# A change to a kernel

A Trainium2 kernel in raw Bass. Each change is traced through the code before it is run; then its result is given, and at the end why.

## The inputs

From the reference program:

~~~python
D_MODEL = 1024
BATCH = 1
SEQ = 128
DEPTH = 2
DEC_BATCH = 1
DEC_SEQ = 128
PAST_LEN = 128
GRID_W = 64
HEAD_DIM = 64
N_MOD = 6
RMS_EPS = 1e-6
N_ATTN_LAYERS = (DEPTH + 1) // 2
N_REC_LAYERS = DEPTH // 2
A_HEADS = D_MODEL // (2 * HEAD_DIM)
A_KV_HEADS = A_HEADS // 4
WINDOW = 128
ROPE_BASE = 10000.0
QBLK = 128
B_HEADS = D_MODEL // (2 * HEAD_DIM)
NA_ROWS = 8
NA_COLS = 16
C_DIM = D_MODEL // 2
C_SHORT = 3
C_EMB = 33
C_FFN = 64
HYENA_MIN_DECAY = math.log(1e-2) / 1.5
HYENA_MAX_DECAY = math.log(1e-2) / 0.3
D_KDIM = 128
D_VDIM = 128
D_HEADS = (D_MODEL // 2) // D_VDIM
D_CHUNK = 32
N_EXPERTS = 64
TOP_K = 8
D_EXPERT = 256
D_SHARED = 256
ROUTE_SCALE = 2.5
MOE_BLK = 128
A_Q = A_HEADS * HEAD_DIM
A_KV = A_KV_HEADS * HEAD_DIM
B_W = B_HEADS * HEAD_DIM
ATTN_SPLITS = (A_Q, A_KV, A_KV, B_W, B_W, B_W)
ATTN_IN = A_Q + 2 * A_KV + 3 * B_W
D_KTOT = D_HEADS * D_KDIM
D_VTOT = D_HEADS * D_VDIM
REC_SPLITS = (3 * C_DIM, D_KTOT, D_KTOT, D_KTOT, D_VTOT, D_VTOT)
~~~

The reference program's inputs, by name, type and shape:

~~~text
x_prompt: float32 [1, 128, 1024]
x_sample: float32 [1, 128, 1024]
cache_a_k: float32 [1, 1, 128, 2, 64]
cache_a_v: float32 [1, 1, 128, 2, 64]
cache_b_k: float32 [1, 1, 128, 8, 64]
cache_b_v: float32 [1, 1, 128, 8, 64]
state_d_fwd: float32 [1, 1, 4, 128, 128]
state_d_bwd: float32 [1, 1, 4, 128, 128]
c: float32 [1, 1024]
c_ctx: float32 [1024]
w_ada: float32 [2, 1024, 6144]
b_ada: float32 [2, 6144]
norm_mix: float32 [2, 1024]
norm_ffn: float32 [2, 1024]
w_in_attn: float32 [1, 1024, 2304]
w_out_attn: float32 [1, 1024, 1024]
sink_a: float32 [1, 8]
rpb_b: float32 [1, 8, 15, 31]
w_in_rec: float32 [1, 1024, 4096]
w_out_rec: float32 [1, 1024, 1024]
conv_w: float32 [1, 3, 1536]
conv_b: float32 [1, 1536]
filt_w1: float32 [1, 33, 64]
filt_b1: float32 [1, 64]
filt_w2: float32 [1, 64, 64]
filt_b2: float32 [1, 64]
filt_w3: float32 [1, 64, 64]
filt_b3: float32 [1, 64]
filt_freq: float32 [1, 64]
filt_w4: float32 [1, 64, 1024]
d_skip: float32 [1, 512]
lb_fwd: float32 [2, 512]
lb_bwd: float32 [2, 512]
norm_d: float32 [1, 128]
w_router: float32 [2, 1024, 64]
router_bias: float32 [2, 64]
w_gate: float32 [2, 64, 1024, 256]
w_up: float32 [2, 64, 1024, 256]
w_down: float32 [2, 64, 256, 1024]
ws_gate: float32 [2, 1024, 256]
ws_up: float32 [2, 1024, 256]
ws_down: float32 [2, 256, 1024]
final_norm: float32 [1024]
~~~

## The kernel

This version passes the check below. Parts that the changes do not touch are left out, as marked.

~~~python
from contextlib import ExitStack
import math
import numpy as np
import concourse.bass as bass
from concourse import mybir
F32 = mybir.dt.float32
BF16 = mybir.dt.bfloat16
I32 = mybir.dt.int32
U8 = mybir.dt.uint8
U32 = mybir.dt.uint32
ALU = mybir.AluOpType
ACT = mybir.ActivationFunctionType
AX = mybir.AxisListType.X
P = 128
D = 1024
KC = D // P
G = 2
NT = 4
ROWS = P // NT
N_MOD = 6
N_ADA = N_MOD * D // 512
EPS = 1e-6
NE, FE = 64, 256
HD = 64
ATTN_IN, REC_IN = 2304, 4096
QA, KA, VA, QB, KB, VB = 0, 512, 640, 768, 1280, 1792
CQ, CF, CI, CG = 1536, 2048, 3072, 3584
GRID_W, NA_COLS = 64, 16
NHD = 4
# ... lines 30 to 34 left out
BIG = 1e30
# ... lines 36 to 41 left out
def constants():
# ... lines 43 to 73 left out
    lo, hi = math.log(1e-2) / 1.5, math.log(1e-2) / 0.3
# ... lines 75 to 100 left out
def trunk_kernel(nc, A, out, place):
    stages = []
    PRE = [("ada", 0), ("ada", 1), ("mod", 0), ("ada", 2), ("ada", 3), ("mod", 1)]
    MID = [("filt", 0), ("in", 0), ("ada", 4), ("ada", 5)] + [("gate", i) for i in range(4)]
# ... lines 105 to 121 left out
        return 2 if kind in ("mod", "in") else 1
    stages += [((kind, i, 0), size(kind)) for kind, i in PRE] + [("hTmix0", 4)]
    stages += [((kind, i, 0), size(kind)) for kind, i in MID] + [("qkT", 9)]
    stages += [((kind, i, 1), size(kind)) for kind, i in ATT]
# ... lines 126 to 134 stand in the diff
                stages += [(f"glaO{g}", 1)]
                if g == 0:
                    stages += [("tailE", 2), ("tailS", 2)]
        stages += [(f"oT{l}", 4), (f"outA{l}", 3), (f"hA{l}", 2), (f"outB{l}", 1)]
        stages += [(("route", 0, l), 1), (f"hB{l}", 2), (("route", 1, l), 1), (f"rsum{l}", 2), (f"tok{l}", 4), (f"pos{l}", 1)]
    J, n_jobs = {}, 0
    for name, n in stages:
# ... lines 142 to 147 stand in the diff
    with ctx:
        def sb(name, shape, dt=F32):
            return ctx.enter_context(nc.sbuf_tensor(name, shape, dt))
        def sem(name):
            return ctx.enter_context(nc.semaphore(name))
# ... lines 153 to 156 left out
        xn = sb("xn", [P, G, D])
        hT = sb("hT", [P, KC, G * P])
# ... lines 159 to 161 left out
        proj = big[:, 12288:20480].rearrange("p (g n) -> p g n", g=G)
        wk = big[:, 20480:32768]
# ... lines 164 to 187 left out
        banks = [ctx.enter_context(nc.psum_tensor(f"bank{i}", [P, 512], F32)) for i in range(8)]
        def cs(name, a=0, n=None):
            lo, hi = place[name]
# ... lines 191 to 214 left out
        hfil = wk[:, 1792:2816].rearrange("p (a n) -> p a n", a=2)
        hdif = wk[:, 2816:3328]
        fw1 = wk[0:33, 3328:3392]
        fw2, fw3 = wk[0:64, 3392:3456], wk[0:64, 3456:3520]
# ... lines 219 to 225 stand in the diff
        ob = wk[:, 10752:11264].rearrange("p (h t) -> p h t", h=NHD)
        S0 = wk[:, 11264:12288].rearrange("p (r h v) -> p r h v", r=2, h=NHD)
        QK = hT[:, :, :].rearrange("p (b a h) t -> p b a (h t)", b=2, a=2)
        gu_slot = [big[:, k * 4096:(k + 1) * 4096].rearrange("p (a c f) -> p a c f", a=2, c=KC) for k in range(U)]
# ... lines 230 to 239 left out
        split = xn
        prod = xn[:, 1, 0:2 * NX * NE].rearrange("p (r g e) -> p r g e", r=NX, g=G)
        rem = xn[:, 0, :]
# ... lines 243 to 247 left out
        mm_done = sem("mm_done")
        ev_done = sem("ev_done")
# ... lines 250 to 281 left out
        y1_ready, r_ready, y2_ready, ysp_ready = sem("y1_ready"), sem("r_ready"), sem("y2_ready"), sem("ysp_ready")
        c_done, acc_read = sem("c_done"), sem("acc_read")
        flag_ready, res_ready, sh_step = sem("flag_ready"), sem("res_ready"), sem("sh_step")
        OV = [{k: sem(f"over{l}_{k}") for k in ("in", "gu", "sg", "step", "h", "y", "add")} for l in range(2)]
# ... lines 286 to 294 stand in the diff
            v = w.rearrange("(p c) n -> p c n", c=KC)
            return [v[:, :, i:min(i + 512, n)] for i in range(0, n, 512)]
        w_cols = {("ada", l): cols(A["w_ada"][l], N_MOD * D) for l in range(2)}
        w_cols |= {("in", 0): cols(A["w_in_attn"][0], ATTN_IN), ("in", 1): cols(A["w_in_rec"][0], REC_IN),
                   ("out", 0): cols(A["w_out_attn"][0], D), ("out", 1): cols(A["w_out_rec"][0], D)}
        sequence = [(kind, 0, i) for kind, i in PRE + MID if kind in ("ada", "in")]
# ... lines 301 to 313 stand in the diff
            return wring[:, n % 3, :].rearrange("p (c n) -> p c n", c=KC)[:, :, 0:order[n].shape[2]]
        def tile_ready(eng, n):
            eng.wait_ge(wt_in[n % 3], 16 * (n // 3 + 1))
        MB = [[banks[(J[f"pos{l}"] + 1 + i) % 8] for i in range(8)] for l in range(2)]
# ... lines 318 to 324 left out
        def fill(pe, j):
            if j >= 8:
                pe.wait_ge(ev_done, j - 7)
            return banks[j % 8]
        def take(eng, j):
            eng.wait_ge(mm_done, j + 1)
            if j:
                eng.wait_ge(ev_done, j)
            return banks[j % 8]
        def drained(eng, j):
            eng.wait_ge(ev_done, j + 1)
        def decayed(eng, lev, which, parts):
# ... lines 337 to 339 left out
            dst = QK[:, lev % 2, which, :].rearrange("p (h t) -> p h t", h=NHD)
            for src, r, k in parts:
                ins = eng.tensor_tensor(par(dst, k), par(glaT[:, src], k), par(E[:, r, :, lev - 1, :], k), ALU.mult)
# ... lines 343 to 345 left out
        def _(sp):
            sp.dma_start(cvec[:, 0, :], A["c_ctx"].rearrange("(p c) -> p c", c=KC)).then_inc(cvec_in, 16)
            sp.dma_start(cvec[:, 1, :], A["c"].rearrange("a (p c) -> (a p) c", c=KC)).then_inc(cvec_in, 16)
            def load_tiles(a, b, early=()):
                for n in range(a, b):
                    if n >= 3 and n - 3 not in early:
                        sp.wait_ge(mm_done, tile_job[n - 3] + 1)
                    sp.dma_start(slot(n), order[n]).then_inc(wt_in[n % 3], 16)
# ... lines 354 to 367 left out
            for l in range(2):
                load_tiles(T["in", 1, 3] if l else 0, T["out", l, 1] + 1)
                sp.wait_ge(mm_done, tile_job[T["out", l, 1]] + 1)
# ... lines 371 to 408 left out
        def _(pool):
# ... lines 410 to 439 left out
            drained(pool, J["in", 4, 0] + 1)
            for o, lo, n in (("new_a_k", KA, 128), ("new_a_v", VA, 128), ("new_b_k", KB, 512), ("new_b_v", VB, 512)):
                pool.dma_start(out[o][0, 0].rearrange("t h d -> t (h d)"), proj[:, 0, lo:lo + n]).then_inc(kv_out, 16)
            pool.wait_ge(x_ready, 1)
            pool.dma_start(wr[:, :, :], A["w_router"][1].rearrange("(p c) e -> p c e", c=KC)).then_inc(wr_in, 16)
            pool.dma_start(lb0[:, 0:512], row(A["lb_fwd"][0], 512)).then_inc(gla_in, 16)
            pool.dma_start(lb0[:, 512:1024], row(A["lb_bwd"][0], 512)).then_inc(gla_in, 16)
            pool.dma_start(lb1[:, 0:512], row(A["lb_fwd"][1], 512)).then_inc(gla_in, 16)
            pool.dma_start(lb1[:, 512:1024], row(A["lb_bwd"][1], 512)).then_inc(gla_in, 16)
            for i in range(3):
# ... lines 450 to 459 stand in the diff
                        to, of = (lo + 1, lo) if d == 0 else (lo, lo + 1)
                        pool.dma_start(shf[to:to + k, s, d, :], proj[of:of + k, g, c0:c0 + 512]).then_inc(shf_in[s], 16)
                    n += 1
            pool.wait_ge(q_ready, 2)
# ... lines 464 to 469 stand in the diff
                    if lev >= 3:
                        pool.wait_ge(mm_done, J["S", g, lev - 2] + 1)
                    decayed(pool, lev, 1, ((1, 0, 0), (2, 1, 1))).then_inc(k_ready, 1)
            keys(0)
            for r, o in enumerate(("new_d_fwd", "new_d_bwd")):
                drained(pool, J["tailS"] + r)
# ... lines 476 to 488 left out
        def _(pe):
            def turn_group(j0, v, g):
                for half in range(2):
# ... lines 492 to 494 left out
                    mm.then_inc(mm_done, 1)
            def transposes(stage, src, ready):
                for g in range(G):
                    ready(g)
                    turn_group(J[stage] + 2 * g, src, g)
            def project_out(l):
                drained(pe, J[f"oT{l}"] + 3)
                for k, (half, g) in enumerate(OUT):
                    if k == 3:
                        pe.wait_ge(xn_ready, 4 * l + 3)
                        turn_group(J[f"hA{l}"], xn, 0)
                    tile_ready(pe, T["out", l, half])
                    bk = fill(pe, OJ[l][k])
                    for c in range(KC):
                        mm = pe.matmul(bk[:, :], hT[:, c, g * P:(g + 1) * P], slot(T["out", l, half])[:, c, :],
                                       start=(c == 0), stop=(c == KC - 1))
                    mm.then_inc(mm_done, 1)
            def project_tile(j, n):
                tile_ready(pe, n)
                w = slot(n)
                for g in range(G):
                    bk = fill(pe, j + g)
                    for c in range(KC):
# ... lines 518 to 527 stand in the diff
                w = slot(T["ada", l, i])
                for c in range(KC):
                    q = c % NT
                    pe.matmul(bk[ROWS * q:ROWS * (q + 1), :], cT[:, c, :], w[:, c, :], start=(c < NT), stop=(c >= KC - NT and q > 0))
                pe.wait_ge(bada_in, 16)
                pe.wait_ge(cst0_in, 16)
                pe.matmul(bk[0:ROWS, :], cs("dup", 2 * (N_ADA * l + i), ROWS), bias24, start=False, stop=True).then_inc(mm_done, 1)
            def ada_mod(i, l):
                v = (0, 1, 3, 4)[i]
                drained(pe, J["ada", 2 * v + 1, l])
                rows_v = ab[v % 2].rearrange("p (k c) -> p c k", c=KC)
                for h in range(2):
                    bk = fill(pe, J["mod", i, l] + h)
                    for c in range(4):
                        mm = pe.transpose(bk[:, c * P:(c + 1) * P], rows_v[:, 4 * h + c, :], ident)
                    mm.then_inc(mm_done, 1)
            def ada_gate(i):
                v, half, g = (2, 5)[i // 4], i // 2 % 2, i % 2
                bk = fill(pe, J["gate", i, 0])
                pe.wait_ge(cst_in, 16)
                drained(pe, J["ada", 2 * v + half, 0])
                pe.matmul(bk[:, :], cs("spread", g * P, P), ab[v % 2][:, half * 512:half * 512 + 512],
                          start=True, stop=True).then_inc(mm_done, 1)
            def ada_keep(i):
                v = (2, 5)[i]
                drained(pe, J["ada", 2 * v + 1, 1])
# ... lines 554 to 557 left out
                mm.then_inc(mm_done, 1)
            def kept_gates():
                pe.wait_ge(selg_ready, 1)
                for i in range(8):
                    pe.matmul(fill(pe, J["gate", i, 1])[:, :], selg[:, i, :], gsave[:, :], start=True, stop=True).then_inc(mm_done, 1)
            def bias_rows(i):
                pe.wait_ge(att_in, 16 * 20)
                pe.matmul(fill(pe, J["nab", i, 0])[:, :], cs("flip"), nab_in[:, 4 * i:4 * i + 4, :].rearrange("p h k -> p (h k)"),
                          start=True, stop=True).then_inc(mm_done, 1)
            def filter_job(kind, i):
# ... lines 568 to 582 left out
                mm.then_inc(mm_done, 1)
            def before_attention():
# ... lines 585 to 590 left out
                transposes("hTmix0", xn, lambda g: pe.wait_ge(xn_ready, g + 1))
                for kind, i in MID:
                    if kind == "in":
                        drained(pe, J["hTmix0"] + 3)
# ... lines 595 to 605 left out
            def attention():
                def tr(j, srcs):
# ... lines 608 to 610 left out
                    mm.then_inc(mm_done, 1)
                def b_blocks(src):
                    return [src[:, i * P:(i + 1) * P] for i in range(4)]
                drained(pe, J["in", 4, 0] + 1)
# ... lines 615 to 624 left out
                drained(pe, J["qkT"] + 8)
                for kind, u in ATT:
# ... lines 627 to 638 left out
                    lo = 64 * half
                    for i in range(n):
                        b = b0 + i
                        if kind == "s":
# ... lines 643 to 650 left out
                            for q, k, off in parts:
                                mm = pe.matmul(bk[:, i * w + off:i * w + off + P], qkT[lo:lo + 64, q, :],
                                               qkT[lo:lo + 64, k, :], start=True, stop=True)
                        elif kind == "t":
                            if i == 0:
                                drained(pe, AJ["s", u])
                                for q in range(4):
                                    mm = pe.transpose(bk[:, q * P:(q + 1) * P], pbuf[:, u % 2, q * P:(q + 1) * P], ident)
                        else:
                            if i == 0:
                                drained(pe, AJ["t", u])
                            h = 4 * half + b if is_a else 2 * b + half
                            own = (proj[:, g, VA + half * HD:VA + (half + 1) * HD] if is_a
                                   else proj[:, g, VB + h * HD:VB + (h + 1) * HD])
                            kv = half if is_a else h
                            vs = [own] if g == 0 else [(cv_a if is_a else cv_b)[:, kv * HD:(kv + 1) * HD], own]
                            for m, v in enumerate(vs):
                                c = (i * len(vs) + m) * P
# ... lines 669 to 686 stand in the diff
                pe.wait_ge(q_ready, g + 1)
                pe.wait_ge(lf_ready, g + 1)
                for i, lo in enumerate((CQ, 0, 512)):
                    bk = fill(pe, J[f"glaT{g}"] + i)
                    for h in range(NHD):
                        mm = pe.transpose(bk[:, h * P:(h + 1) * P], pr[:, lo + h * P:lo + (h + 1) * P], ident)
                    mm.then_inc(mm_done, 1)
                def decays(n):
                    i, r, h = n // 8, n // 4 % 2, n % 4
                    bk = fill(pe, J["E", g, n])
                    lo = CF + r * 512 + h * P
                    pe.matmul(bk[:, :], pr[:, lo:lo + P], cs("expo", r * 1024 + i * 512, 512),
# ... lines 699 to 704 stand in the diff
                        pe.wait_ge(k_ready, 7 * g + lev)
                    bk = fill(pe, J["S", g, lev])
                    for h in range(NHD):
                        c = slice(h * P, (h + 1) * P)
# ... lines 709 to 713 left out
                    mm.then_inc(mm_done, 1)
# ... lines 715 to 717 left out
                drained(pe, J["S", g, 7])
# ... lines 719 to 721 left out
                bk = fill(pe, J[f"glaO{g}"])
                for h in range(NHD):
                    c = slice(h * P, (h + 1) * P)
# ... lines 725 to 728 left out
                mm.then_inc(mm_done, 1)
                if g == 0:
                    for r in range(2):
                        pe.matmul(fill(pe, J["tailE"] + r)[:, :], cs("tail", r * P, P), pr[:, CF + r * 512:CF + r * 512 + 512],
                                  start=True, stop=True).then_inc(mm_done, 1)
                    for r in range(2):
# ... lines 735 to 739 left out
                        mm.then_inc(mm_done, 1)
            def route(g, l):
                drained(pe, (J[f"hA{l}"], J[f"hB{l}"])[g] + 1)
# ... lines 743 to 747 left out
                mm.then_inc(mm_done, 1)
            def route_sums(l):
                for g in range(G):
                    drained(pe, J["route", g, l])
                    bk = fill(pe, J[f"rsum{l}"] + g)
                    pe.matmul(bk[:, 0:NE], lt[:, g, :], cs("pair"), start=True, stop=True).then_inc(mm_done, 1)
            def tokens(l):
                for g in range(G):
                    for half in range(2):
# ... lines 757 to 759 left out
                        mm.then_inc(mm_done, 1)
            def positions(l):
# ... lines 762 to 768 left out
                pe.matmul(bk[:, 2 * NE:3 * NE], ones, sel[:, 1, :], start=False, stop=True).then_inc(mm_done, 1)
# ... lines 770 to 783 left out
            def shared_gate_up(l):
                drained(pe, J[f"rsum{l}"] + 1)
# ... lines 786 to 789 left out
            def shared_down(l):
                pe.wait_ge(sh_h, l + 1)
                pe.wait_ge(d_in[l][0], 16)
                pe.wait_ge(ev_done, J[f"pos{l}"] + 1)
                dense_down(d_slot[0], ACC[l], sh_y, False)
            def experts(l):
# ... lines 796 to 874 left out
                with pe.If(pe.value_load(flagi[0:1, 0:1], min_val=0, max_val=1) > 0):
                    pe.wait_ge(acc_read, l + 1)
                    with pe.Fori(0, NE) as e:
# ... lines 878 to 882 left out
                        pe.wait_ge(ov["add"], 4 * e)
                        dense_down(d_slot[0], ACC[l], ov["y"], True)
            for l in range(2):
                if l == 0:
                    before_attention()
                    attention()
                    ready = lambda g: drained(pe, AJ["v", NU - 1])
# ... lines 890 to 897 stand in the diff
                transposes(f"oT{l}", xn, ready)
                project_out(l)
                route(0, l)
                pe.wait_ge(xn_ready, 4 * l + 4)
                turn_group(J[f"hB{l}"], xn, 1)
# ... lines 903 to 909 left out
        def _(act):
            steps = [0]
            def link(ins):
                steps[0] += 1
                ins.then_inc(act_step, 1)
                act.wait_ge(act_step, steps[0])
            def sumsq(n):
# ... lines 917 to 925 left out
                dst = fin[:, g, :] if n >= 8 else xn[:, g, :]
                if n in (2, 6):
                    act.wait_ge(mm_done, J[f"oT{n // 4}"] + 4)
                elif n in (4, 5):
                    act.wait_ge(mm_done, J["hB0"] + 2)
                act.activation(dst, x[:, g, :], ACT.Square, accum_out=st[:, 2 * g:2 * g + 1]).then_inc(ssq_ready, 1)
# ... lines 932 to 941 left out
            def to_hT(j0, l, which, g):
# ... lines 943 to 947 left out
                a.then_inc(ev_done, 1)
            def copy_job(j, dst, n=512):
                bk = take(act, j)
                act.activation(dst, bk[:, 0:n], ACT.Copy).then_inc(ev_done, 1)
            def oT(l):
                for g in range(G):
                    for half in range(2):
                        j = J[f"oT{l}"] + 2 * g + half
                        bk = take(act, j)
                        act.activation(hT[:, 4 * half:4 * half + 4, g * P:(g + 1) * P],
                                       bk[:, :].rearrange("p (c t) -> p c t", c=4), ACT.Copy).then_inc(ev_done, 1)
            def softmaxes():
                for kind, u in ATT:
                    if kind == "ada":
                        copy_job(J["ada", u, 1], ab[u // 2 % 2][:, u % 2 * 512:u % 2 * 512 + 512])
                    if kind == "keep":
                        bk = take(act, J["keep", u, 1])
                        r = slice(2 * ROWS * u, 2 * ROWS * (u + 1))
                        act.activation(gsave[r, :], bk[r, :], ACT.Copy).then_inc(ev_done, 1)
# ... lines 967 to 971 left out
                    bk = take(act, AJ["s", u])
                    if u >= 2:
                        act.wait_ge(mm_done, AJ["t", u - 2] + 1)
# ... lines 975 to 978 left out
                    if not is_a:
                        a.then_inc(ev_done, 1)
                    if is_a:
                        act.activation(s[:, 4, 0:n], s[:, 3, 0:n], ACT.Exp).then_inc(ev_done, 1)
            def lower_bounds():
# ... lines 984 to 1002 stand in the diff
                act.wait_ge(q_ready, 2)
                for n in range(16):
                    i, r, h = n // 8, n // 4 % 2, n % 4
# ... lines 1006 to 1011 stand in the diff
                        act.activation(QK[:, 1, r, :], bk[:, :], ACT.Exp).then_inc(ev_done, 1)
                    for r in range(2):
                        copy_job(J["tailS"] + r, QK[:, 0, r, :])
                act.wait_ge(oss_ready, g + 1)
                act.activation(st[:, 8 + 4 * g:12 + 4 * g], st[:, 16 + 4 * g:20 + 4 * g], ACT.Sqrt).then_inc(oms_ready, 1)
            def route(g, l):
                bk = take(act, J["route", g, l])
                act.activation(lt[:, g, :], bk[:, 0:P], ACT.Copy).then_inc(ev_done, 1)
            def route_sums(l):
                for g in range(G):
                    bk = take(act, J[f"rsum{l}"] + g)
                    if l:
                        act.wait_ge(tok_ready, 4)
                    act.activation(rt[:, g, 0, :], bk[:, 0:NE], ACT.Sigmoid).then_inc(ev_done, 1)
            def tokens(l):
                for n in range(4):
                    act.wait_ge(mm_done, J[f"tok{l}"] + n + 1)
                    bk = banks[(J[f"tok{l}"] + n) % 8]
                    act.activation(xb[:, n // 2, 0, 4 * (n % 2):4 * (n % 2) + 4, :].rearrange("p c t -> p (c t)"), bk[:, :],
                                   ACT.Copy).then_inc(split_ready, 1)
            def dense_sigmoid(s, bk):
                act.activation(sgd, bk[:, :], ACT.Sigmoid).then_inc(s, 1)
            def experts(l):
# ... lines 1035 to 1041 left out
                def sig(p):
                    after(act, gu_done, base + p + 1)
                    act.activation(sgs, gub[:, 0:256], ACT.Sigmoid).then_inc(sg_ready, 1)
                def top_parts(p):
                    after(act, sl_ready, base + p + 1)
                    for half in range(2):
                        after(act, y_filled, 2 * (base + p) + half + 1)
                        act.activation(ysp[:, 0, half * 512:(half + 1) * 512], yb[half][:, :], ACT.Copy,
                                       scale=sl[:, 1:2]).then_inc(y1_ready, 1)
# ... lines 1051 to 1077 left out
            act.activation(csg[:, :, :], cvec[:, :, :], ACT.Sigmoid).then_inc(c_sig, 1)
            for l in range(2):
# ... lines 1080 to 1083 left out
                if l == 0:
                    for kind, i in MID:
# ... lines 1086 to 1088 left out
                        elif kind == "spec":
                            copy_job(J["spec", i, 0], spec[:, i, :])
                        elif kind == "in" and i == 0:
                            for g in range(G):
                                bk = take(act, J["in", 0, 0] + g)
                                act.activation(proj[:, g, 0:512].rearrange("p (h k d) -> p k h d", k=2, d=HD),
                                               bk[:, :].rearrange("p (k h d) -> p k h d", k=2, d=HD), ACT.Copy).then_inc(ev_done, 1)
                        elif kind == "in":
                            n = 512 if i < 4 else 256
                            for g in range(G):
                                copy_job(J["in", i, 0] + g, proj[:, g, i * 512:i * 512 + n], n)
                    softmaxes()
# ... lines 1101 to 1109 stand in the diff
                oT(l)
                sumsq(4 * l + 2)
                sumsq_half(l, 0)
                to_hT(J[f"hA{l}"], l, 1, 0)
# ... lines 1114 to 1116 left out
                act.activation(st[:, 15:16], cvec[:, 0, 0:1], ACT.Sigmoid)
# ... lines 1118 to 1125 left out
        def _(dve):
            steps = [0]
            def link(ins):
                steps[0] += 1
                ins.then_inc(dve_step, 1)
                dve.wait_ge(dve_step, steps[0])
            def norm(n):
# ... lines 1133 to 1135 left out
                if n in (3, 7):
                    dve.scalar_tensor_tensor(out=s, in0=s, scalar=1.0 / D, in1=st[:, 14:15], op0=ALU.mult, op1=ALU.add).then_inc(ms_ready, 1)
                else:
                    dve.tensor_scalar(s, s, 1.0 / D, EPS, ALU.mult, ALU.add).then_inc(ms_ready, 1)
                dve.wait_ge(rt_ready, n + 1)
                link(dve.reciprocal(st[:, 4 + g:5 + g], st[:, 2 * g + 1:2 * g + 2]))
                if n < 8:
                    dve.tensor_scalar(xn[:, g, :], x[:, g, :], st[:, 4 + g:5 + g], None, ALU.mult).then_inc(xn_ready, 1)
# ... lines 1144 to 1147 left out
            def to_hT(j, l, which, g):
                dve.wait_ge(mm_done, j + 1)
                bk = banks[j % 8]
                for i in range(4):
                    c = 4 + i
                    if i == 3:
                        dve.wait_ge(ev_done, j)
                    ins = dve.tensor_scalar(hT[:, c, g * P:(g + 1) * P], bk[:, i * P:(i + 1) * P], mod[:, l, 2 * which + 1, c, g:g + 1],
                                            mod[:, l, 2 * which, c, g:g + 1], ALU.mult, ALU.add)
                ins.then_inc(ev_done, 1)
            def ada_tile(i):
                bk = take(dve, J["ada", i, 0])
                dve.tensor_copy(ab[i // 2 % 2][:, i % 2 * 512:i % 2 * 512 + 512], bk[:, :]).then_inc(ev_done, 1)
            def ada_gate(i, l):
                bk = take(dve, J["gate", i, l])
                half, g = i // 2 % 2, i % 2
                dve.tensor_copy(gates[:, g, i // 4, half * 512:(half + 1) * 512], bk[:, :]).then_inc(ev_done, 1)
            def ada_mod(i, l):
                j = J["mod", i, l]
                for h in range(2):
                    bk = take(dve, j + h)
                    src = bk[:, :].rearrange("p (c q r) -> p c r q", c=4, q=NT)[:, :, 0:G, :]
                    dve.tensor_reduce(mod[:, l, i, 4 * h:4 * h + 4, :], src, AX, ALU.add).then_inc(ev_done, 1)
                if i % 2:
                    drained(dve, j + 1)
# ... lines 1173 to 1177 left out
                    dve.sem_inc(mod_ready, 1)
# ... lines 1179 to 1209 left out
            def filter_layer(i):
# ... lines 1211 to 1213 left out
                dve.tensor_scalar(a, bk[0:64, 0:P], fsm[:, i:i + 1], fsm[:, 3:4], ALU.add, ALU.mult).then_inc(ev_done, 1)
                drained(dve, j)
# ... lines 1216 to 1220 left out
            def filter_taps(i):
# ... lines 1222 to 1225 left out
                dve.tensor_tensor(hfil[:, i, :], bk[:, :], cs("window"), ALU.mult).then_inc(ev_done, 1)
                if i == 0:
                    return
                drained(dve, j)
# ... lines 1230 to 1233 left out
            def bias_rows(i):
                bk = take(dve, J["nab", i, 0])
                dve.tensor_tensor(nab[:, 4 * i:4 * i + 4, :], bk[:, :].rearrange("p (h k) -> p h k", h=4),
                                  cs("namask").unsqueeze(1).to_broadcast([P, 4, P]), ALU.add).then_inc(ev_done, 1)
# ... lines 1238 to 1251 left out
            def attention():
# ... lines 1253 to 1279 left out
                def values(u):
                    g, is_a, half, b0, n = UNITS[u]
                    bk = take(dve, AJ["v", u])
                    dst = xn[:, g, 0:512].rearrange("p (k b d) -> p k b d", k=2, d=HD)[:, half, b0:b0 + n, :] if is_a else \
# ... lines 1284 to 1299 left out
            def add_out(l):
                drained(dve, J["gate", 7, l])
                for k, (half, g) in enumerate(OUT):
# ... lines 1303 to 1309 left out
                    ins = dve.tensor_tensor(x[:, g, c], x[:, g, c], tmp, ALU.add)
# ... lines 1311 to 1322 left out
            def top8(l):
# ... lines 1324 to 1326 left out
                for g in range(G):
                    ins = dve.max(out=best[:, g, :], in_=bi[:, g, :])
                link(ins)
                for g in range(G):
                    ins = dve.match_replace(out=sel[:, g, :], in_to_replace=best[:, g, :], in_values=bi[:, g, :], imm_value=-BIG)
# ... lines 1332 to 1338 left out
                for g in range(G):
                    ins = dve.tensor_scalar(gx[:, g, 0:NE], gx[:, g, 0:NE], st[:, 12 + g:13 + g], 2.5, ALU.mult, ALU.mult)
# ... lines 1341 to 1379 left out
            def tokens(l):
                for n in range(4):
# ... lines 1382 to 1386 left out
                    dve.tensor_tensor(rem, bk[:, :], part[0], ALU.subtract).then_inc(ev_done, 1)
                    drained(dve, J[f"tok{l}"] + n)
# ... lines 1389 to 1396 left out
            def experts(l):
# ... lines 1398 to 1411 left out
                def turned(p):
# ... lines 1413 to 1415 left out
                    for q in range(2):
                        r = slice(CAP * q, CAP * (q + 1))
                        a = 256 + 4 * q
                        ins = dve.tensor_scalar(sl[r, 1:2], tb[r, a + 1:a + 2], tb[r, a + 2:a + 3], tb[r, a + 3:a + 4], ALU.add, ALU.add)
                    ins.then_inc(sl_ready, 1)
                def low_parts(p):
# ... lines 1422 to 1427 left out
                    for half in range(2):
                        h = slice(half * 512, (half + 1) * 512)
                        after(dve, y2_ready, 2 * (base + p) + half + 1)
                        ins = dve.tensor_tensor(ysp[:, 2, h], rem[:, h], ysp[:, 1, h], ALU.subtract)
                    ins.then_inc(ysp_ready, 1)
# ... lines 1433 to 1458 left out
                for g in range(G):
                    for half in range(2):
                        h = slice(half * 512, (half + 1) * 512)
                        tmp = xn[:, g, h]
                        ins = dve.tensor_tensor(tmp, acc[2 * g + half][:, :], gates[:, g, 1, h], ALU.mult)
                        if g == G - 1 and half:
                            ins.then_inc(acc_read, 1)
# ... lines 1466 to 1470 left out
                dve.sem_inc(x_ready, 1)
            def overflow(l):
                ov = OV[l]
                dve.wait_ge(flag_ready, l + 1)
                with dve.If(dve.value_load(flagi[0:1, 0:1], min_val=0, max_val=1) > 0):
# ... lines 1476 to 1481 left out
                    for r in range(NX):
                        for k in range(3):
                            seen = pick[:, r, k, :].unsqueeze(1).to_broadcast([P, G, NE])
                            for lo in (float(CAP * (k + 1)), float(CAP * (k + 2))):
# ... lines 1486 to 1492 left out
                                op = ALU.subtract if lo == CAP * (k + 1) else ALU.add
# ... lines 1494 to 1496 left out
                    with dve.Fori(0, NE) as e:
                        dense_hidden(ov["sg"], e + 1, ov["step"], 5 * e + n + 1, ov["h"], MB[l][0], MB[l][1])
                        for i in range(4):
                            g, half = i // 2, i % 2
                            h = slice(half * 512, (half + 1) * 512)
                            tmp = xn[:, 0, 512:1024]
                            dve.wait_ge(ov["y"], 4 * e + i + 1)
                            dve.scalar_tensor_tensor(out=tmp, in0=ACC[l][i][:, :], scalar=rest[:, g, bass.ds(e, 1)],
                                                     in1=gates[:, g, 1, h], op0=ALU.mult, op1=ALU.mult).then_inc(ov["add"], 1)
                            dve.wait_ge(ov["add"], 4 * e + i + 1)
                            dve.tensor_tensor(x[:, g, h], x[:, g, h], tmp, ALU.add).then_inc(ov["step"], 1)
                            dve.wait_ge(ov["step"], 5 * e + n + 2 + i)
            def hyena():
                link(dve.memset(shf[:, :, :, :], 0.0))
                for s in range(2):
                    dve.sem_inc(shf_free, 1)
                dve.wait_ge(gla_in, 64)
# ... lines 1514 to 1521 stand in the diff
                        dve.wait_ge(shf_in[s], 64 * (n // 2 + 1))
                        link(dve.tensor_tensor(u, u, convw[:, 1, c], ALU.mult))
                        for d, tap in ((0, 0), (1, 2)):
                            link(dve.tensor_tensor(shf[:, s, d, :], shf[:, s, d, :], convw[:, tap, c], ALU.mult))
                            link(dve.tensor_tensor(u, u, shf[:, s, d, :], ALU.add))
# ... lines 1527 to 1534 stand in the diff
                    j = J["hyena"] + 2 * g
                    yr, yi, t = hyt[:, g, 0, :], hyt[:, g, 1, :], hyp
                    zr = take(dve, j)
                    link(dve.tensor_tensor(yr, zr[:, :], sA, ALU.mult))
                    dve.tensor_tensor(yi, zr[:, :], sB, ALU.mult).then_inc(ev_done, 1)
                    zi = take(dve, j + 1)
                    link(dve.tensor_tensor(t, zi[:, :], sB, ALU.mult))
                    link(dve.tensor_tensor(yr, yr, t, ALU.subtract))
                    dve.tensor_tensor(t, zi[:, :], sD, ALU.mult).then_inc(ev_done, 1)
# ... lines 1544 to 1569 stand in the diff
                def build(lev):
                    if lev in (1, 5):
                        drained(dve, J["E", g, 7 if lev == 1 else 15])
                    if lev >= 3:
                        dve.wait_ge(mm_done, J["S", g, lev - 2] + 1)
                    decayed(dve, lev, 0, ((0, 0, 1), (0, 1, 0))).then_inc(qk_ready, 1)
                def empty(lev):
                    bk = take(dve, J["S", g, lev])
                    b4 = bk[:, :].rearrange("p (h t) -> p h t", h=NHD)
                    if lev == 0:
                        dve.tensor_tensor(accS, b4, ident.unsqueeze(1).to_broadcast([P, NHD, P]), ALU.mult).then_inc(ev_done, 1)
                    else:
                        mask = lmask[:, (lev - 1) * P:lev * P].unsqueeze(1).to_broadcast([P, NHD, P])
                        dve.copy_predicated(accS, mask, b4).then_inc(ev_done, 1)
# ... lines 1584 to 1588 left out
                if g == 1:
                    dve.wait_ge(mm_done, J["S", 1, 7] + 1)
                    for r in range(2):
                        ins = dve.tensor_tensor(QK[:, 0, r, :].rearrange("p (h t) -> p h t", h=NHD), glaT[:, 0],
                                                E[:, r, :, 7, :], ALU.mult)
                        link(ins) if r == 0 else ins.then_inc(qc_ready, 1)
                bk = take(dve, J[f"glaO{g}"])
                dve.tensor_copy(ob, bk[:, :].rearrange("p (h t) -> p h t", h=NHD)).then_inc(ev_done, 1)
                drained(dve, J[f"glaO{g}"])
                if g == 0:
                    for r in range(2):
                        drained(dve, J["tailE"] + r)
# ... lines 1601 to 1606 left out
                dve.tensor_scalar(ms, ms, 1.0 / P, EPS, ALU.mult, ALU.add).then_inc(oss_ready, 1)
# ... lines 1608 to 1612 left out
                dve.tensor_tensor(xn[:, g, 512:1024].rearrange("p (h t) -> p h t", h=NHD), ob,
                                  proj[:, g, CG:CG + 512].rearrange("p (h t) -> p h t", h=NHD), ALU.mult).then_inc(o_ready, 1)
# ... lines 1615 to 1618 left out
            for l in range(2):
# ... lines 1620 to 1623 left out
                else:
                    norm(4)
                    norm(5)
                    for g in range(G):
# ... lines 1628 to 1634 stand in the diff
                top8(l)
                tokens(l)
                positions(l)
                experts(l)
# ... lines 1639 to 1666 left out
~~~

## The check

Each version is built for the chip and then run in the instruction-level simulator with its race detector on. The run must end, and the outputs must be finite and agree with the reference within bounds. A version can fail by a data race, a semaphore race, a deadlock, NaN or inf, wrong values, a read of memory that it has not written, or a refusal by the build. The simulator fills memory that was never written with NaN and refuses most reads of bytes that still belong to an earlier tile.

## Change 1, to the kernel above

~~~diff
--- before.py
+++ after.py
@@ -126,9 +126,10 @@
     for l in range(2):
         if l == 1:
             stages += [("hTmix1", 4)] + [(("gate", i, 1), 1) for i in range(8)]
-            stages += [("proj1", 16), ("hyena", 6)]
+            stages += [(("p1", i), 2) for i in range(4)] + [("hyena", 4), (("p1", 4), 2), ("hyenaI", 2), (("p1", 5), 2), (("p1", 6), 2)]
             for g in range(G):
                 stages += [(f"glaT{g}", 3)] + [(("E", g, n), 1) for n in range(8)]
+                stages += [(("p1", 7), 2)] if g == 0 else []
                 for lev in range(8):
                     stages += [(("S", g, lev), 1)]
                     stages += [(("E", g, 8 + 2 * lev + n), 1) for n in range(2)] if lev < 4 else []
@@ -142,6 +143,7 @@
         J[name] = n_jobs
         n_jobs += n
     AJ = {(kind, u): J[kind, u, 1] for kind, u in ATT}
+    IN1 = [0, 1, 2, 4, 5, 3, 6, 7]
     OUT = [(0, 0), (1, 0), (0, 1), (1, 1)]
     OJ = [[J[f"outA{l}"], J[f"outA{l}"] + 1, J[f"outA{l}"] + 2, J[f"outB{l}"]] for l in range(2)]
     ctx = ExitStack()
@@ -219,7 +221,7 @@
         dsk = wk[0:1, 3520:4032]
         fw4 = wk[0:64, 4032:5056]
         lb0, lb1, lbt = wk[:, 10240:11264], wk[:, 11264:12288], wk[:, 8192:9216]
-        sgq = wk[:, 0:1024].rearrange("p (g n) -> p g n", g=G)
+        sgq = xn[:, :, 512:1024]
         E = wk[:, 0:8192].rearrange("p (r h l t) -> p r h l t", r=2, h=NHD, l=8)
         glaT = wk[:, 8192:10240].rearrange("p (a h t) -> p a h t", a=4, h=NHD)
         accS = wk[:, 10240:10752].rearrange("p (h t) -> p h t", h=NHD)
@@ -286,9 +288,9 @@
         farg_ready = sem("farg_ready")
         hf_ready = sem("hf_ready")
         shf_free, z_ready, y_spec_ready = sem("shf_free"), sem("z_ready"), sem("y_spec_ready")
-        hy_done = sem("hy_done")
-        lbd_ready, lb_ready, sg3_ready, f_ready, lf_ready, q_ready = (
-            sem("lbd_ready"), sem("lb_ready"), sem("sg3_ready"), sem("f_ready"), sem("lf_ready"), sem("q_ready"))
+        lbd_ready, lb_ready, fs_ready, f_ready, lf_ready = (
+            sem("lbd_ready"), sem("lb_ready"), sem("fs_ready"), sem("f_ready"), sem("lf_ready"))
+        q_ready, sq_ready, sg_gate = sem("q_ready"), sem("sq_ready"), sem("sg_gate")
         k_ready, qk_ready, qc_ready, ko_ready = sem("k_ready"), sem("qk_ready"), sem("qc_ready"), sem("ko_ready")
         oss_ready, oms_ready, g_ready = sem("oss_ready"), sem("oms_ready"), sem("g_ready")
         def cols(w, n):
@@ -301,13 +303,13 @@
         sequence += [("ada", 1, i) for i in range(N_ADA)] + [("out", 0, i) for i in range(2)]
         sequence += [("in", 1, i) for i in range(8)] + [("out", 1, i) for i in range(2)]
         T = {k: n for n, k in enumerate(sequence)}
-        order = [w_cols[name, l][i] for name, l, i in sequence]
+        order = [w_cols[name, l][IN1[i] if (name, l) == ("in", 1) else i] for name, l, i in sequence]
         tile_job = []
         for name, l, i in sequence:
             if name == "ada":
                 tile_job += [J["ada", i, l]]
             elif name == "in":
-                tile_job += [J["proj1"] + 2 * i + 1 if l else J["in", i, 0] + 1]
+                tile_job += [J["p1", i] + 1 if l else J["in", i, 0] + 1]
             else:
                 tile_job += [OJ[l][2 + i]]
         def slot(n):
@@ -450,10 +452,9 @@
                 pool.dma_start(convw[:, i, :], row(A["conv_w"][0, i], 1536)).then_inc(conv_in, 16)
             pool.dma_start(convw[:, 3, :], row(A["conv_b"][0], 1536)).then_inc(conv_in, 16)
             n = 0
-            for g in range(G):
-                for b in range(3):
-                    if n == 0:
-                        drained(pool, J["proj1"] + 5)
+            for b in range(3):
+                for g in range(G):
+                    drained(pool, J["p1", b] + g)
                     pool.wait_ge(shf_free, n + 1)
                     s, c0 = n % 2, b * 512
                     for d, lo, k in ((0, 0, 112), (0, 112, 15), (1, 0, 112), (1, 112, 15)):
@@ -464,6 +465,8 @@
             for r, w in enumerate(("state_d_fwd", "state_d_bwd")):
                 pool.dma_start(S0[:, r, :, :], A[w][0, 0].rearrange("h k v -> k h v")).then_inc(s0_in, 16)
             def keys(g):
+                if g == 0:
+                    pool.wait_ge(mm_done, J["p1", 7] + 2)
                 for lev in range(1, 8):
                     if lev in (1, 5):
                         drained(pool, J["E", g, 7 if lev == 1 else 15])
@@ -518,10 +521,6 @@
                         mm = pe.matmul(bk[:, 0:w.shape[2]], hT[:, c, g * P:(g + 1) * P], w[:, c, :],
                                        start=(c == 0), stop=(c == KC - 1))
                     mm.then_inc(mm_done, 1)
-            def project(stage, l, name, last_stage):
-                drained(pe, last_stage)
-                for i in range(len(w_cols[name, l])):
-                    project_tile(J[stage] + 2 * i, T[name, l, i])
             def ada_tile(i, l):
                 bk = fill(pe, J["ada", i, l])
                 tile_ready(pe, T["ada", l, i])
@@ -669,18 +668,28 @@
                                 mm = pe.matmul(bk[:, i * HD:(i + 1) * HD], pTbuf[:, u % 2, c:c + P], v,
                                                start=(m == 0), stop=(m == len(vs) - 1))
                     mm.then_inc(mm_done, 1)
-            def hyena():
+            def hyena_forward():
                 for g in range(G):
                     pe.wait_ge(z_ready, g + 1)
                     for i in range(2):
                         pe.matmul(fill(pe, J["hyena"] + 2 * g + i)[:, :], cs("dft", i * P, P), proj[:, g, 512:1024],
                                   start=True, stop=True).then_inc(mm_done, 1)
+            def hyena_inverse():
                 for g in range(G):
                     pe.wait_ge(y_spec_ready, g + 1)
-                    bk = fill(pe, J["hyena"] + 4 + g)
+                    bk = fill(pe, J["hyenaI"] + g)
                     for i in range(2):
                         mm = pe.matmul(bk[:, :], cs("dft", (4 + i) * P, P), hyt[:, g, i, :], start=(i == 0), stop=(i == 1))
                     mm.then_inc(mm_done, 1)
+            def project_in1():
+                drained(pe, J["hTmix1"] + 3)
+                for i in range(4):
+                    project_tile(J["p1", i], T["in", 1, i])
+                hyena_forward()
+                project_tile(J["p1", 4], T["in", 1, 4])
+                hyena_inverse()
+                project_tile(J["p1", 5], T["in", 1, 5])
+                project_tile(J["p1", 6], T["in", 1, 6])
             def gla(g):
                 pr = proj[:, g, :]
                 v = pr[:, CI:CI + 512]
@@ -699,6 +708,8 @@
                               start=True, stop=True).then_inc(mm_done, 1)
                 for n in range(8):
                     decays(n)
+                if g == 0:
+                    project_tile(J["p1", 7], T["in", 1, 7])
                 for lev in range(8):
                     pe.wait_ge(qk_ready, 8 * g + lev + 1)
                     if lev:
@@ -890,8 +901,7 @@
                 else:
                     transposes("hTmix1", xn, lambda g: pe.wait_ge(xn_ready, 4 + g + 1))
                     kept_gates()
-                    project("proj1", 1, "in", J["hTmix1"] + 3)
-                    hyena()
+                    project_in1()
                     gla(0)
                     gla(1)
                     ready = lambda g: pe.wait_ge(o_ready, g + 1)
@@ -984,19 +994,24 @@
                 act.wait_ge(lbd_ready, 1)
                 act.activation(lb0, lbt, ACT.Sigmoid).then_inc(lb_ready, 1)
                 act.activation(lb1, lbt, ACT.Sigmoid, scale=-1.0).then_inc(lb_ready, 1)
-            def gla_gates():
-                for g in range(G):
-                    pr = proj[:, g, :]
-                    act.wait_ge(hy_done, g + 1)
-                    act.activation(pr[:, 0:1024], pr[:, CF:CF + 1024], ACT.Sigmoid, scale=-1.0).then_inc(sg3_ready, 1)
-                    act.wait_ge(sg3_ready, 4 * g + 1)
-                    act.activation(pr[:, CF:CF + 1024], pr[:, CF:CF + 1024], ACT.Sigmoid).then_inc(sg3_ready, 1)
-                    act.activation(sgq[:, g, :], pr[:, CQ:CQ + 512], ACT.Sigmoid).then_inc(sg3_ready, 1)
-                    act.activation(pr[:, 1024:1536], pr[:, CG:CG + 512], ACT.Sigmoid).then_inc(sg3_ready, 1)
-                for g in range(G):
-                    pr = proj[:, g, :]
+            def plain(i, lo):
+                for g in range(G):
+                    copy_job(J["p1", i] + g, proj[:, g, lo:lo + 512])
+            def forget(i, r):
+                for g in range(G):
+                    bk = take(act, J["p1", i] + g)
+                    act.activation(proj[:, g, CF + r * 512:CF + r * 512 + 512], bk[:, :], ACT.Sigmoid).then_inc(ev_done, 1)
+                    drained(act, J["p1", i] + g)
+                    act.sem_inc(fs_ready, 1)
+            def half_silu(i, dst, s):
+                for g in range(G):
+                    act.wait_ge(mm_done, J["p1", i] + g + 1)
+                    act.activation(dst[g], banks[(J["p1", i] + g) % 8][:, :], ACT.Sigmoid).then_inc(s, 1)
+            def logs():
+                for g in range(G):
+                    f = proj[:, g, CF:CF + 1024]
                     act.wait_ge(f_ready, g + 1)
-                    act.activation(pr[:, CF:CF + 1024], pr[:, CF:CF + 1024], ACT.Ln).then_inc(lf_ready, 1)
+                    act.activation(f, f, ACT.Ln).then_inc(lf_ready, 1)
             def gla(g):
                 for i in range(3):
                     copy_job(J[f"glaT{g}"] + i, glaT[:, i, :, :].rearrange("p h t -> p (h t)"))
@@ -1006,6 +1021,8 @@
                     bk = take(act, J["E", g, n])
                     act.activation(E[:, r, h, 4 * i:4 * i + 4, :].rearrange("p l t -> p (l t)"), bk[:, :],
                                    ACT.Exp).then_inc(ev_done, 1)
+                    if g == 0 and n == 7:
+                        half_silu(7, [proj[:, k, 1024:1536] for k in range(G)], sg_gate)
                 if g == 0:
                     for r in range(2):
                         bk = take(act, J["tailE"] + r)
@@ -1101,9 +1118,13 @@
                 else:
                     lower_bounds()
                     act.wait_ge(kv_out, 64)
-                    for i in range(16):
-                        copy_job(J["proj1"] + i, proj[:, i % 2, (i // 2) * 512:(i // 2) * 512 + 512])
-                    gla_gates()
+                    for i in range(3):
+                        plain(i, 512 * i)
+                    forget(3, 0)
+                    forget(4, 1)
+                    half_silu(5, [sgq[:, g, :] for g in range(G)], sq_ready)
+                    logs()
+                    plain(6, CI)
                     gla(0)
                     act.wait_ge(st_out, 32)
                     gla(1)
@@ -1514,8 +1535,8 @@
                 dve.tensor_tensor(lbt, lb1, lb0, ALU.subtract).then_inc(lbd_ready, 1)
                 dve.wait_ge(conv_in, 64)
                 n = 0
-                for g in range(G):
-                    for b in range(3):
+                for b in range(3):
+                    for g in range(G):
                         s = n % 2
                         c = slice(b * 512, (b + 1) * 512)
                         u = proj[:, g, c]
@@ -1527,8 +1548,9 @@
                         dve.sem_inc(shf_free, 1)
                         link(dve.tensor_tensor(u, u, convw[:, 3, c], ALU.add))
                         n += 1
-                    z = proj[:, g, 512:1024]
-                    dve.tensor_tensor(z, z, proj[:, g, 1024:1536], ALU.mult).then_inc(z_ready, 1)
+                        if b == 2:
+                            z = proj[:, g, 512:1024]
+                            dve.tensor_tensor(z, z, proj[:, g, 1024:1536], ALU.mult).then_inc(z_ready, 1)
                 dve.wait_ge(lb_ready, 2)
                 sA, sB, sD = (spec[:, i, :] for i in range(3))
                 for g in range(G):
@@ -1544,26 +1566,32 @@
                     drained(dve, j + 1)
                     dve.tensor_tensor(yi, yi, t, ALU.add).then_inc(y_spec_ready, 1)
                     dve.wait_ge(y_spec_ready, g + 1)
-                for g in range(G):
-                    j = J["hyena"] + 4 + g
-                    y = take(dve, j)
+                forget(0)
+                for g in range(G):
+                    y = take(dve, J["hyenaI"] + g)
                     dve.tensor_tensor(xn[:, g, 0:512], y[:, :], proj[:, g, 0:512], ALU.mult).then_inc(ev_done, 1)
-                    drained(dve, j)
-                    dve.sem_inc(hy_done, 1)
-            def gla_gates():
-                for g in range(G):
-                    pr = proj[:, g, :]
-                    dve.wait_ge(sg3_ready, 4 * g + 4)
-                    f = pr[:, CF:CF + 1024]
-                    link(dve.tensor_tensor(pr[:, 0:1024], pr[:, 0:1024], lb1, ALU.mult))
-                    link(dve.tensor_tensor(f, f, lb1, ALU.mult))
-                    dve.tensor_tensor(f, f, lb0, ALU.add).then_inc(f_ready, 1)
-                    q = pr[:, CQ:CQ + 512]
-                    dve.tensor_tensor(q, q, sgq[:, g, :], ALU.mult).then_inc(q_ready, 1)
-                    gg = pr[:, CG:CG + 512]
-                    link(dve.tensor_tensor(gg, gg, pr[:, 1024:1536], ALU.mult))
+                    drained(dve, J["hyenaI"] + g)
+                forget(1)
+            def forget(r):
+                for g in range(G):
+                    c = slice(r * 512, r * 512 + 512)
+                    f = proj[:, g, CF + r * 512:CF + r * 512 + 512]
+                    dve.wait_ge(fs_ready, 2 * r + g + 1)
+                    link(dve.tensor_tensor(f, f, lb1[:, c], ALU.mult))
+                    link(dve.tensor_tensor(f, f, lb0[:, c], ALU.add))
+                    if r:
+                        dve.tensor_scalar(proj[:, g, 0:1024], proj[:, g, CF:CF + 1024], -1.0, 1.0, ALU.mult, ALU.add).then_inc(f_ready, 1)
+            def silu_job(i, half, lo, s):
+                for g in range(G):
+                    dve.wait_ge(s, g + 1)
+                    bk = take(dve, J["p1", i] + g)
+                    ins = dve.tensor_tensor(proj[:, g, lo:lo + 512], bk[:, :], half[g], ALU.mult)
+                    ins.then_inc(ev_done, 1)
+                    drained(dve, J["p1", i] + g)
             def gla(g):
                 drained(dve, J[f"glaT{g}"] + 2)
+                if g == 0:
+                    silu_job(7, [proj[:, k, 1024:1536] for k in range(G)], CG, sg_gate)
                 if g == 1:
                     dve.wait_ge(st_out, 32)
                 dve.tensor_tensor(glaT[:, 3], glaT[:, 1], glaT[:, 2], ALU.add).then_inc(qk_ready, 1)
@@ -1628,7 +1656,9 @@
                         to_hT(J["hTmix1"] + 2 * g + 1, 1, 0, g)
                     kept_gates()
                     hyena()
-                    gla_gates()
+                    silu_job(5, [sgq[:, g, :] for g in range(G)], CQ, sq_ready)
+                    dve.sem_inc(q_ready, 1)
+                    dve.sem_inc(q_ready, 1)
                     gla(0)
                     gla(1)
                 add_out(l)
~~~

### Trace

1. Hunks in order.
   - Stages: `proj1` (16) and `hyena` (6) become `p1` 0–3, `hyena` (4), `p1` 4, `hyenaI` (2), `p1` 5, 6, with `p1` 7 after E 0–7 of g=0. Jobs and banks change.
   - `IN1` permutes column tiles; `order` and `tile_job` follow it.
   - `sgq` moves from `wk` to `xn[:, :, 512:1024]`.
   - `hy_done` and `sg3_ready` go; `fs_ready`, `sq_ready`, `sg_gate` come.
   - Pool: the shift loop becomes b-outer, with a per-job `drained`; `keys(0)` gains a wait on `mm_done`.
   - PE: `project` goes; hyena is split; `project_in1` is added; tile 7 sits inside `gla(0)`.
   - ACT: `plain`, `forget`, `half_silu`, `logs`.
   - DVE: b-outer convolution, `forget`, `silu_job`, `q_ready` by `sem_inc`.

2. Job numbers. Let x = J["p1",0]. Then `p1` 0–3 are x..x+7, hyena x+8..x+11, `p1` 4 x+12,13, hyenaI x+14,15, `p1` 5 x+16,17, `p1` 6 x+18,19, glaT0 x+20..22, E0–7 x+23..30, `p1` 7 x+31,32, S0 x+33. The total is 16+6 = 22 both before and after, so later job numbers, and the banks in `MB`, keep their values. PE issues tiles 0–3, forward, 4, inverse, 5, 6, `glaT`, eight `decays`, tile 7, S: the same order as the list. `mm_done` counts therefore name the right jobs.

3. Column mapping. Position 3 loads tile 4 (2048 = CF), 4 loads 5 (2560), 5 loads 3 (1536 = CQ), 6 loads 3072 = CI, 7 loads 3584 = CG. ACT uses `forget(3, 0)`, `forget(4, 1)`, `half_silu(5,…)` and `plain(6, CI)`, and DVE's `silu_job` writes job 5 to CQ and job 7 to CG. All agree. `tile_job` is J["p1", i] + 1, the second row group's job at that position, so a slot is reloaded only after its last reader.

4. Does the evacuation order deadlock? `take` needs ev_done ≥ j.
   - First trips: ACT drains x..x+5 by `plain`, then x+6,7 by `forget(3,0)`, giving ev_done x+8. Pool waits `drained(pool, J["p1", b] + g)` per block, so convolution proceeds.
   - DVE raises `z_ready`; PE runs x+8..11; DVE drains them to x+12.
   - ACT `forget(4,1)` takes x+12,13 → x+14. DVE, having passed `forget(0)` on fs_ready 1 and 2, takes x+14,15 → x+16.
   - ACT `half_silu(5)` waits only on mm_done x+17, x+18; PE fill of x+17 needs ev_done x+10. DVE `forget(1)` uses fs_ready 3, 4 from ACT and gives f_ready; `silu_job(5)` drains x+16,17.
   - ACT `logs` needs f_ready 1, 2, then `plain(6)` takes x+18, after DVE's drain. No cycle appears.

5. Late trips: PE fill x+31 needs ev_done x+24, which is E0 drained; x+32 needs E1. ACT finishes E7 (ev_done x+31) and calls `half_silu(7)` on mm_done x+32 and x+33. DVE, past `drained` of glaT+2, waits `sg_gate` 1, takes x+31, then x+32, reaching x+33. PE's S level 0 waits `qk_ready`, which DVE raises next. SP's load of tile 7 waits for tile 4's job, already issued. The chain ends.

6. Is `hT` overwritten while tile 7 still reads it? `QK = hT[...]`, and tile 7 now runs inside `gla(0)`. Pool's writer is guarded by `pool.wait_ge(mm_done, J["p1", 7] + 2)` = x+33, both jobs done. DVE's `build` comes after `silu_job(7)`, whose second `take` also waits mm_done x+33. ACT's QK writes come with the tails, after S jobs. This new overlap is closed at every writer.

7. Bank conflicts from the double read. ACT's sigmoid reads banks[(x+16)%8] outside `take`. DVE reads it only after `dve.wait_ge(s, g + 1)`, and that increment is attached to the activation. PE's refill, x+24, waits ev_done x+17, after DVE's read. While DVE reads g=0's bank, ACT reads the next bank. The PSUM page of the Trainium skill makes bank × quadrant the thing to guard; these accesses are guarded or in different banks. The x+31,32 pair behaves likewise. Each DVE product has one PSUM input, as that page requires.

8. `sgq` in `xn`. Earlier readers are PE's hTmix1 transposes; ACT's write waits for a later mm_done, and matmuls complete in program order by the TensorE page. DVE's norm writes preceded those transposes through `xn_ready`. Hyena output goes to columns 0:512, disjoint. The later `xn[:, g, 512:1024]` write in DVE's `gla` follows `drained` of the product that read `sgq`. Both row groups are written before being read.

9. `proj` reuse. `1 - f` overwrites 0:1024. The x0 columns 0:512 are read by the hyenaI product, closed by `drained`; z was read by PE's forward job, whose mm_done DVE waited for. `half_silu(7)` writes 1024:1536, last read by the z product before `z_ready`, hence before hyena's drains that ACT already awaited. Shift DMAs reading the block finish before the in-place multiply through `shf_in` = 64*(n//2+1): n=0 gives 64, n=2 128, n=5 192 in slot 1. Block (b,g) uses the same n on Pool and DVE.

10. Gate values. With lb0 = sigmoid(t) and lb1 = sigmoid(-t), f = lb1·s + lb0, so 1 − f = lb1(1 − s), which equals the old lb1·sigmoid(−x) apart from fp32 rounding. In `forget(1)` the links finish the second half before `tensor_scalar` reads 1024 columns; `forget(0)` linked the first half. ACT's in-place Ln waits for `f_ready` attached to that very read. PE reads keys after `lf_ready`, which follows f_ready for that g.

11. Removed waits: `hy_done` ordered sigmoid overwrites after hyena; the sigmoids no longer overwrite 0:1024, and DVE itself does so later. `q_ready` now rises twice by `sem_inc`, after both `drained` calls; the PSUM page's warning about sequencer increments is met by that wait. Pool's S0 DMA over `lb1` waits q_ready 2, after linked reads of lb1. E and glaT in `wk` follow hyenaI's drains, so DVE's spec/hyt reads and PE's hyt reads are over. `v` from `plain(6)` drains at x+20, before S.

12. Lines left out may hold other `wring` or `big` traffic; the printed lines give no ground for a fault there. The riskiest new access is tile 7's read of `hT` beside the QK writers, closed by `pool.wait_ge(mm_done, J["p1", 7] + 2)` and by the second `take` in `silu_job(7)`. No fault has been found, so the forecast is that the version passes.

Verdict before the run: it passes the check (chance of passing: 86 in 100).

### Result

The version passed the check. It also gave the right result on a Trainium2 chip.

## Why change 1 passed

A near version failed with a data race:

~~~text
RaceCondition: Single-core race (core 0)
WRITE(hT) without proper synchronization with prior op READ(hT) which is PE instruction #3795, but this WRITE is only synchronized with PE instructions through #3788.
Prior Instruction I-2689 :  PE Matmult out=[dt.float32@bank7_set:[[512, 128], [1, 512]]] in=[dt.float32@big_set+11264:[[32768, 128], [1, 512]], dt.float32@hT_set+1536:[[2048, 128], [1, 128]]] start_tensor_calc=False stop_tensor_calc=False tile_size=(128, 128) tile_position=(0, 0) 
[cut]
~~~

From that version to this one:

~~~diff
--- before.py
+++ after.py
@@ -466,4 +466,6 @@
                 pool.dma_start(S0[:, r, :, :], A[w][0, 0].rearrange("h k v -> k h v")).then_inc(s0_in, 16)
             def keys(g):
+                if g == 0:
+                    pool.wait_ge(mm_done, J["p1", 7] + 2)
                 for lev in range(1, 8):
                     if lev in (1, 5):
~~~

The easiest place to break was `hT`. `project_tile(J["p1", 7], T["in", 1, 7])` now runs inside `gla(0)`, and `QK` is a view of `hT`. Without the added wait, the last printed wait before Pool's `keys(0)` writes `QK` at level 1 is `drained(pool, J["E", g, 7 if lev == 1 else 15])`. That covers PE work through E job 7, one job short of tile 7.

The added `pool.wait_ge(mm_done, J["p1", 7] + 2)` holds Pool until both tile 7 jobs are complete. DVE's own `QK` writes are ordered by the `take` in `silu_job(7)`.

The near version lacks exactly that wait. Its message reports a WRITE of `hT` synchronized with PE through #3788, against a READ by PE #3795. The read is at `hT_set+1536`, which is chunk 6, row group 0 (256 elements per chunk). Level 1 with `which` 1 writes chunks 6 and 7 of `hT`, so the address fits. If #3788 is the last decay matmul, #3795 is the seventh matmul of tile 7's first job. The writer is not named; Pool is the likely one, because the Pool wait is the only difference.

The deciding rule comes from the code, and the message confirms it: a wait on E job 7 does not cover jobs issued after it.

The trace in hindsight. The forecast was right. Step 6 decided it: it asked whether `hT` is overwritten while tile 7 reads it and closed Pool's writer with the very line the near version lacks. The recount agrees: E job 7 is x+30, tile 7 is x+31 and x+32, the wait is x+33. Step 11's claim about `spec` and `hyt` reads rests on definitions that are left out, and step 12 leaves other `wring` and `big` traffic open; the passing run settles both for the simulator on the paths it executed, and the correct chip result adds one run.

To carry over. When a matmul is moved later, past a point where its operand's buffer is reused under another view, check that every engine writing that view is ordered after the moved matmul's completion, by its own count or a later one, directly or through another engine, since a wait on the job just before it leaves the read open.
